# A change to a kernel

A Trainium2 kernel in raw Bass. Each change is traced through the code before it is run; then its result is given, and at the end why.

## The inputs

From the reference program:

~~~python
D_MODEL = 1024
BATCH = 1
SEQ = 512
DEPTH = 1
RET_HEADS = 4
RET_QK_DIM = 128
RET_V_DIM = 256
MLSTM_HEADS = 4
MLSTM_QK_DIM = 128
MLSTM_V_DIM = 256
CONV_WIDTH = 4
CHUNK = 128
ROPE_BASE = 10000.0
N_GROUPS = 4
EXPERTS_PER_GROUP = 8
N_EXPERTS = N_GROUPS * EXPERTS_PER_GROUP
TOP_K = 2
D_EXPERT = 512
MOE_BLOCK = 128
NORM_EPS = 1e-6
RET_QK = RET_HEADS * RET_QK_DIM
RET_V = RET_HEADS * RET_V_DIM
M_QK = MLSTM_HEADS * MLSTM_QK_DIM
M_V = MLSTM_HEADS * MLSTM_V_DIM
IN_SPLITS = (RET_QK, RET_QK, RET_V, RET_V, M_QK, M_QK, M_V, M_V, MLSTM_HEADS, MLSTM_HEADS, D_MODEL, D_MODEL)
D_IN = RET_QK * 2 + RET_V * 2 + M_QK * 2 + M_V * 2 + MLSTM_HEADS * 2 + D_MODEL * 2
kernel_name = "hybrid_retention_mlstm_hmoe"
_drawn_inputs = setup_inputs
def setup_inputs(seed: int = 0) -> dict:
    key = jax.random.key(seed)
    ks = jax.random.split(key, 24)
    L, D = DEPTH, D_MODEL
    def nrm(k, shape, scale):
        return jax.random.normal(k, shape, jnp.float32) * scale
    return {
        "x": nrm(ks[0], (BATCH, SEQ, D), 1.0),
        "norm_mix_w": 1.0 + nrm(ks[1], (L, D), 0.02),
        "w_in": nrm(ks[2], (L, D, D_IN), D ** -0.5),
        "ret_gn_w": 1.0 + nrm(ks[3], (L, RET_V), 0.02),
        "w_ret_branch": nrm(ks[4], (L, RET_V, D), RET_V ** -0.5),
        "mlstm_conv_w": nrm(ks[5], (L, CONV_WIDTH, 1, 2 * M_QK), CONV_WIDTH ** -0.5),
        "mlstm_conv_b": nrm(ks[6], (L, 2 * M_QK), 0.01),
        "b_igate": nrm(ks[7], (L, MLSTM_HEADS), 0.1),
        "b_fgate": jnp.linspace(3.0, 6.0, MLSTM_HEADS, dtype=jnp.float32)[None, :] + nrm(ks[8], (L, MLSTM_HEADS), 0.1),
        "mlstm_gn_w": 1.0 + nrm(ks[9], (L, M_V), 0.02),
        "w_mlstm_branch": nrm(ks[10], (L, M_V, D), M_V ** -0.5),
        "w_out": nrm(ks[11], (L, D, D), D ** -0.5),
        "norm_ffn_w": 1.0 + nrm(ks[12], (L, D), 0.02),
        "w_group": nrm(ks[13], (L, D, N_GROUPS), D ** -0.5),
        "b_group": nrm(ks[14], (L, N_GROUPS), 0.01),
        "w_expert_router": nrm(ks[15], (L, D, N_EXPERTS), D ** -0.5),
        "b_expert_router": nrm(ks[16], (L, N_EXPERTS), 0.01),
        "w_gate": nrm(ks[17], (L, N_EXPERTS, D, D_EXPERT), D ** -0.5),
        "w_up": nrm(ks[18], (L, N_EXPERTS, D, D_EXPERT), D ** -0.5),
        "w_down": nrm(ks[19], (L, N_EXPERTS, D_EXPERT, D), D_EXPERT ** -0.5),
        "norm_final_w": 1.0 + nrm(ks[20], (D,), 0.02),
    }
def setup_inputs(seed=0):
    import zlib
    import numpy as np
    out = dict(_drawn_inputs(seed))
    spreads = {}
    factors = {'ret_gn_w': 16.858,
     'mlstm_conv_b': 4.263,
     'b_igate': 64.0,
     'mlstm_gn_w': 10.724,
     'b_group': 16.979,
     'b_expert_router': 14.912,
     'norm_final_w': 8.726,
     'norm_ffn_w': 5.019}
    for name, (base, spread) in spreads.items():
        noise = np.random.default_rng([zlib.crc32(name.encode()), seed]).standard_normal(out[name].shape)
        drawn = base * np.exp(spread * noise) if base else spread * noise
        out[name] = jnp.asarray(drawn.astype(out[name].dtype))
    for name, factor in factors.items():
        out[name] = (out[name] * factor).astype(out[name].dtype)
    return out
~~~

## The kernel

This version passes the check below. Parts that the changes do not touch are left out, as marked.

~~~python
import concourse.bass as bass
from concourse import mybir
from contextlib import ExitStack
F32 = mybir.dt.float32
F32R = mybir.dt.float32r
F16 = mybir.dt.float16
I32 = mybir.dt.int32
ALU = mybir.AluOpType
ACT = mybir.ActivationFunctionType
AX = mybir.AxisListType
P = 128
T = 512
D = 1024
TT = T // P
KD = D // P
H = 4
DK = 128
DV = 256
DA = DV + 1
NE, NG, EG = 32, 4, 8
FE = 512
KF = FE // P
CAP = 64
ROUNDS = T // CAP
EPS = 1e-6
BIG = 1e30
COUNT_SHIFT = 1000
KB = 1024
C_RQ, C_RK, C_RV, C_RG = 0, 512, 1024, 2048
C_MQ, C_MK, C_MV, C_MO = 3072, 3584, 4096, 5120
C_IF, C_GR, C_GM = 6144, 6152, 7176
B_RQ, B_RK, B_RV, B_MQ, B_MK, B_MV, B_RG, B_GR, B_GM, B_MO, B_WR, B_WM, B_WO = 0, 1, 2, 4, 5, 6, 8, 10, 12, 14, 16, 18, 20
BLOCKS = 22
IN_COLS = [C_RQ, C_RK, C_RV, C_RV + 512, C_MQ, C_MK, C_MV, C_MV + 512, C_RG, C_RG + 512,
           C_GR, C_GR + 512, C_GM, C_GM + 512, C_MO, C_MO + 512]
CHANNEL_MAJOR = {B_MQ, B_MK, B_GR, B_GR + 1, B_GM, B_GM + 1, B_WR, B_WR + 1, B_WM, B_WM + 1}
MIX_PAIRS = 4 * BLOCKS
RING = 4
LEAD = RING - 1
MIX_RAW = 3
MOE_RAW = 12
E_PAIRS = 12
R_PAIRS = NE * E_PAIRS
K_IDENT = 0
K_RMASK = K_IDENT + P
K_NOTYET = K_RMASK + H * P
K_BEFORE = K_NOTYET + P
K_QDEC = K_BEFORE + P
K_SEL64 = K_QDEC + H * P
K_COS = K_SEL64 + CAP
K_SIN = K_COS + TT * 64
K_KDEC = K_SIN + TT * 64
K_SLOT = K_KDEC + H
K_PRIO = K_SLOT + CAP
K_TOK = K_PRIO + NE
K_SELH = K_TOK + 2 * TT
K_END = K_SELH + H * P
GAMMA = [1.0 - 2.0 ** (-5.0 - h) for h in range(H)]
def hybrid_block(nc, x, norm_mix_w, w_in, ret_gn_w, w_ret, conv_w, conv_b, b_i, b_f, mlstm_gn_w, w_mlstm, w_out,
                 norm_ffn_w, w_group, b_group, w_router, b_router, w_gate, w_up, w_down, norm_final_w, consts, out):
    ctx = ExitStack()
    with ctx:
        base = -(-nc.sbuf_base // 64) * 64
        def at(name, kib, shape, dt=F32):
            return nc.alloc_sbuf_tensor_at(name, shape, dt, offset=base + int(kib * KB))
        def sem(name):
            return ctx.enter_context(nc.semaphore(name))
# ... lines 68 to 116 left out
        us = at("us", 178.5, [P, KF, P])
        sg = at("sg", 180.5, [P, KF * CAP])
        hf = at("hf", 181.5, [P, KF * CAP])
        wrow = at("wrow", 184.5, [P, D])
        wrt = at("wrt", 188.5, [P, KD, 36])
        brt = at("brt", 189.75, [P, 36])
        rt = at("rt", 190, [P, 8, TT * NE])
        kc = at("kc", 194, [P, K_SELH])
        rest = 194 + (K_SELH * 4 + 63) // 64 * 64 / KB
        class Small:
            top = rest
        def small(name, shape, dt=F32):
            n = 1
            for s in shape[1:]:
                n *= s
            t = at(name, Small.top, shape, dt)
            Small.top += -(-n * 4 // 32) * 32 / KB
            return t
# ... lines 135 to 137 left out
        bif = small("bif", [H, 2])
        stat = small("stat", [P, 4, 16])
        rret = small("rret", [P, 16])
        ssq = small("ssq", [P, 16])
# ... lines 142 to 161 left out
        pj = ctx.enter_context(nc.psum_tensor("pj", [P, 4, 512], F32))
        cb = ctx.enter_context(nc.psum_tensor("cb", [P, 4, 512], F32))
        h_dram = nc.dram_tensor("h_scratch", [T, D], F32).ap()
        y_dram = nc.dram_tensor("y_scratch", [2 * T, D], F32).ap()
# ... lines 166 to 194 left out
        h2_ok, h2_out, h2T_ps, h2T_v, h2T_a = (sem(n) for n in (
            "h2_ready", "h2_in_dram", "h2_turned", "h2T_by_vector", "h2T_by_scalar"))
        lg_ps, e1_in, e1_ok, e2_in, e2_ok, hot_in, pos_ps, hot_ok, tab_ps, tab_ok, cnt_ok = (sem(n) for n in (
            "logits", "group_exponents", "group_exps", "expert_exponents", "expert_exps", "routed", "positions",
            "one_hot_ready", "table_in_psum", "table_ready", "counts_ready"))
# ... lines 200 to 209 left out
        def stage_of(st):
            if st < 2:
                return st, 0
            if st == R_PAIRS // 4 - 1:
                return 2, NE - 1
            kind = (st - 2) % 3
            return kind, 1 + (st - 2) // 3 - (kind == 2)
        def wait_pair_used(eng, r, i, t):
            used0 = 3 * BLOCKS + r * (3 * R_PAIRS // 4)
            if t < RING:
                if t < 3:
                    eng.wait_ge(pair_used, used0 - 3 + t + 1)
                elif isinstance(r, int):
                    eng.wait_ge(full[3], BLOCKS)
                else:
                    eng.wait_ge(y_f, r * NE)
                return
            st, j = divmod(t - RING, 4)
            if j < 3:
                eng.wait_ge(pair_used, used0 + 3 * st + j + 1 + i * 18)
            else:
                kind, e = stage_of(st)
                eng.wait_ge((g_f, u_f, y_f)[kind], r * NE + i * 2 + e + 1)
        def wait_mix_pair(eng, q):
            if q % 4 == 3:
                eng.wait_ge(full[3], q // 4 + 1)
            else:
                eng.wait_ge(pair_used, 3 * (q // 4) + q % 4 + 1)
        def moe_raw(t):
            m = t // 2
            return raw_moe[m % MOE_RAW][:, 2 * (t % 2):2 * (t % 2) + 2, :], m % MOE_RAW, m // MOE_RAW + 1
        LOADS = R_PAIRS // 2 // MOE_RAW
        @block.sync
        def _(sp):
# ... lines 244 to 251 left out
            def mix_chunk(n):
                b, half = divmod(n, 2)
                if b < B_WR:
                    w, c0 = w_in[0], IN_COLS[b]
                else:
                    w, c0 = (w_ret, w_mlstm, w_out)[(b - B_WR) // 2][0], 512 * (b % 2)
                if n >= MIX_RAW:
                    sp.wait_ge(wl_ok, 2 * (n - MIX_RAW) + 2)
                sp.dma_start(raw_mix[n % MIX_RAW][:, :, :],
                             w[512 * half:512 * (half + 1), c0:c0 + 512].rearrange("(k p) n -> p k n", p=P))\
                    .then_inc(raw_in[n % MIX_RAW], 16)
# ... lines 263 to 278 left out
            def moe_chunk(m, i, used):
                kind, e = stage_of(m // 2)
                e, half, s = i * 2 + e, m % 2, m % MOE_RAW
                if used is not None:
                    sp.wait_ge(wl_ok, used)
                if kind == 2:
                    wd = w_down[0][e] if isinstance(e, int) else w_down[0][bass.ds(e, 1)].rearrange("a f d -> (a f) d")
                    sp.dma_start(raw_moe[s][:, :, :].rearrange("p (f c) n -> p f (c n)", f=2),
                                 wd.rearrange("(p f) n -> p f n", f=KF)[:, 2 * half:2 * half + 2, :]).then_inc(moe_in[s], 16)
                else:
                    w = (w_gate, w_up)[kind][0]
                    wg = w[e] if isinstance(e, int) else w[bass.ds(e, 1)].rearrange("a f d -> (a f) d")
                    sp.dma_start(raw_moe[s][:, :, :],
                                 wg.rearrange("(p k) n -> p k n", k=KD)[:, 4 * half:4 * half + 4, :]).then_inc(moe_in[s], 16)
            def round_chunks(r):
                last = R_PAIRS // 2 - MOE_RAW
                def used(m):
                    return r * R_PAIRS + (MIX_PAIRS + 2 * (m - MOE_RAW) + 2)
                if not isinstance(r, int):
                    for m in range(MOE_RAW):
                        moe_chunk(m, 0, used(m))
                with sp.Fori(0, last // MOE_RAW - 1, 1) as i:
                    for m in range(MOE_RAW, 2 * MOE_RAW):
                        moe_chunk(m, i, i * (2 * MOE_RAW) + used(m))
                for m in range(last, last + MOE_RAW):
                    moe_chunk(m, 0, used(m))
            sp.wait_ge(mo_v, 8)
            moe_chunk(0, 0, None)
            moe_chunk(1, 0, None)
            sp.wait_ge(full[3], B_WO)
            for m in range(2, 6):
                moe_chunk(m, 0, None)
            sp.wait_ge(mgl_ok, KD)
            moe_chunk(6, 0, None)
            moe_chunk(7, 0, None)
            sp.wait_ge(full[3], BLOCKS)
            for m in range(8, MOE_RAW):
                moe_chunk(m, 0, None)
            round_chunks(0)
            sp.wait_ge(cnt_ok, 1)
            most = sp.value_load(cnt[0:1, 0:1], min_val=0, max_val=T)
            with sp.Fori(1, ROUNDS, 1) as r:
                with sp.If(most > r * CAP):
                    round_chunks(r)
            sp.wait_ge(scat_ok, 1)
# ... lines 324 to 331 left out
        def _(pe):
            def turn(o, i, k=P):
                return nc.tensor.transpose(o, i, kc[0:k, K_IDENT:K_IDENT + k])
# ... lines 335 to 347 left out
            def mix_half(b, j, half, ah, al):
# ... lines 349 to 351 left out
                for i in (2 * half, 2 * half + 1):
# ... lines 353 to 355 left out
                    for kk in range(2):
                        k = 2 * j + kk
                        if b in CHANNEL_MAJOR:
                            ops = ((wh[:, s, kk, cols], ah[:, k, :]), (wh[:, s, kk, cols], al[:, k, :]), (wl[:, s, kk, cols], ah[:, k, :]))
                        else:
                            ops = ((ah[:, k, cols], wh[:, s, kk, :]), (al[:, k, cols], wh[:, s, kk, :]), (ah[:, k, cols], wl[:, s, kk, :]))
                        for n, (lhsT, rhs) in enumerate(ops):
# ... lines 363 to 367 left out
            def ret_scores(c, h):
                i, cs = 4 * c + h, slice(c * P, (c + 1) * P)
                if i == 0:
                    pe.wait_ge(rqT_ok, TT)
                    pe.wait_ge(rkT_ok, TT)
                    pe.wait_ge(gb_ok, H)
                elif i >= 2:
                    pe.wait_ge(r_out, i - 1)
                nc.tensor.matmul(cb[:, i % 2, 0:P], rkT[:, h, cs], rqT[:, h, cs], start=True, stop=True).then_inc(r_s, 1)
            def ret_products(c, h):
                i, cs, hv = 4 * c + h, slice(c * P, (c + 1) * P), slice(h * DV, (h + 1) * DV)
                pe.wait_ge(r_st, i + 1)
                m = nc.tensor.matmul(cb[:, i % 2, P:P + DV], st[:, i % 2, :], rvo[:, c, hv], start=True, stop=c == 0)
                if c > 0:
                    pe.wait_ge(r_R, i - 3)
                    m = nc.tensor.matmul(cb[:, i % 2, P:P + DV], rqT[:, h, cs], Rst[:, h, :], start=False, stop=True)
                if c < TT - 1:
                    if i >= 2:
                        pe.wait_ge(r_R, i - 1)
                    m = nc.tensor.matmul(cb[:, 2 + i % 2, 0:DV], rkn[:, c, h * P:(h + 1) * P], rvo[:, c, hv], start=True, stop=True)
                m.then_inc(r_o, 1)
            def ml_scores(c, h):
                i, cs = 4 * c + h, slice(c * P, (c + 1) * P)
                if i == 0:
                    pe.wait_ge(r_out, 16)
                    pe.wait_ge(r_R, 12)
                    pe.wait_ge(mqk_ok, 8)
                elif i >= 2:
                    pe.wait_ge(m_h, i - 1)
                    pe.wait_ge(m_C, min(i - 1, 12))
                nc.tensor.matmul(cb[:, i % 2, 0:P], mkT[:, h, cs], mqT[:, h, cs], start=True, stop=True)
                turn(cb[:, 2 + i % 2, 0:P], mkT[:, h, cs]).then_inc(m_s, 1)
            def ml_products(c, h):
                i, cs = 4 * c + h, slice(c * P, (c + 1) * P)
                pe.wait_ge(m_st, i + 1)
                m = nc.tensor.matmul(cb[:, i % 2, P:P + DA], st[:, i % 2, :], mva[:, c, h, :], start=True, stop=c == 0)
                if c > 0:
                    pe.wait_ge(m_C, i - 3)
                    pe.wait_ge(wq_ok, H)
                    m = nc.tensor.matmul(cb[:, i % 2, P:P + DA], gbc[:, h, cs], Cst[:, h, :], start=False, stop=True)
                pe.wait_ge(m_wk, i + 1)
                if c < TT - 1:
                    m = nc.tensor.matmul(cb[:, 2 + i % 2, P:P + DA], wk[:, i % 2, :], mva[:, c, h, :], start=True, stop=True)
                m.then_inc(m_o, 1)
            def turn_out(n, src):
                if n == 0:
                    pe.wait_ge(m_h, 16)
                    pe.wait_ge(ret_ok, 16)
                elif n >= 4:
                    pe.wait_ge(tr_l, n - 3)
                if n in (8, 12):
                    pe.wait_ge(hm_ok, (n - 4) // 4)
                for t in range(TT):
                    m = turn(cb[:, n % 4, t * P:(t + 1) * P], src(t, n % KD))
                m.then_inc(tr_ps, 1)
            for b in range(BLOCKS):
                act = (hTh, hTl) if b < B_WR else (retTh, retTl) if b < B_WM else (mixTh, mixTl) if b < B_WO else (mrgTh, mrgTl)
                if b == B_RK:
                    pe.wait_ge(gwl_ok, 2)
# ... lines 427 to 480 left out
            for k in range(KD):
                if k == 0:
                    pe.wait_ge(tr_l, 2 * KD)
                if k < TT:
                    pe.wait_ge(h2_ok, TT)
                else:
                    pe.wait_ge((h2T_v, h2T_a)[k % 2], (k - 4) // 2 + 1)
                for t in range(TT):
# ... lines 489 to 500 left out
            for t in range(TT + 1):
                for t2 in range(min(t + 1, TT)):
                    w_ = kc[:, K_BEFORE:K_BEFORE + P] if t2 == t else onesq[:, :]
                    m = nc.tensor.matmul(pj[:, 1, t * NE:(t + 1) * NE], w_, rt[:, 0, t2 * NE:(t2 + 1) * NE], start=t2 == 0, stop=t2 == min(t, TT - 1))
            m.then_inc(pos_ps, 1)
            def weights_pair(r, i, t, lhs, banks, first, last):
                pe.wait_ge(wl_ok, r * R_PAIRS + i * 24 + (MIX_PAIRS + t + 1))
                one = banks[0] == banks[1]
                for kk in range(2):
                    for n, w_ in enumerate((wh, wl)):
                        m = nc.tensor.matmul(pj[:, banks[kk], :], lhs(kk), w_[:, t % RING, kk, :],
                                             start=first and n == 0 and not (one and kk == 1),
                                             stop=last and n == 1 and not (one and kk == 0))
                return m
            def turn_x(E, par, n):
                if E is not None:
                    pe.wait_ge(xl_ok, E)
                pe.wait_ge(gat[par], n * 16 + 16)
                pe.sem_inc(pe_past, 1)
                for k in range(KD):
                    m = turn(cb[:, 0, k * CAP:(k + 1) * CAP], xg[:, par, k * P:(k + 1) * P], CAP)
                m.then_inc(xT_ps, 1)
            def gate_or_up(r, i, E, par, t, up):
                if not up:
                    pe.wait_ge(xl_ok, E + 1)
                if not isinstance(E, int) or E > 0:
                    pe.wait_ge((gs_ok, us_ok)[up], E)
                for j in range(4):
                    m = weights_pair(r, i, t + j, lambda kk: xsp[par][:, 2 * j + kk, :], (up, up), j == 0, j == 3)
                    m.then_inc((g_f, u_f)[up] if j == 3 else pair_used, 1)
            def turn_gu(E, par):
                pe.wait_ge(gs_ok, E + 1)
                pe.wait_ge(us_ok, E + 1)
                pe.wait_ge(hf_ok, E + 1)
                for a in range(2):
                    for f in range(KF):
                        m = nc.tensor.matmul(cb[:, 1, (a * KF + f) * CAP:(a * KF + f + 1) * CAP], us[:, f, :] if a else gs[:, par, f, :],
                                             kc[:, K_SEL64:K_SEL64 + CAP], start=True, stop=True)
                m.then_inc(gt_ps, 1)
            def down(r, i, E, t):
                pe.wait_ge(hl_ok, E + 1)
                pe.wait_ge(yo_ok, E + 1)
                for j in range(4):
                    m = weights_pair(r, i, t + j, lambda kk: hsp[:, j, :], (2, 3), j == 0, j == 3)
                    m.then_inc(y_f if j == 3 else pair_used, 1)
            def moe_round(r):
                E0, n0 = r * NE, r * (NE // 2)
                pe.wait_ge(hot_ok, r + 1)
                for e in range(NE):
                    for t in range(TT):
                        m = nc.tensor.matmul(cb[0:CAP, 2, 2 * e:2 * e + 2], hot[:, t, e, :], val[:, t, e, :], start=t == 0, stop=t == TT - 1)
                m.then_inc(tab_ps, 1)
                turn_x(None if isinstance(r, int) else E0, 0, n0)
                gate_or_up(r, 0, E0, 0, 0, 0)
                turn_x(E0 + 1, 1, n0)
                gate_or_up(r, 0, E0, 0, 4, 1)
                def expert(i, e, par, t, last):
                    E = E0 + i * 2 + e
                    gate_or_up(r, i, E, par, t, 0)
                    turn_gu(E - 1, 1 - par)
                    if not last:
                        turn_x(E + 1, 1 - par, n0 + i + (e + 1) // 2)
                    gate_or_up(r, i, E, par, t + 4, 1)
                    down(r, i, E - 1, t + 8)
                with pe.Fori(0, NE // 2 - 1, 1) as i:
                    expert(i, 1, 1, 8, False)
                    expert(i, 2, 0, 20, False)
                expert(0, NE - 1, 1, 8 + E_PAIRS * (NE - 2), True)
                turn_gu(E0 + NE - 1, 1)
                down(r, 0, E0 + NE - 1, R_PAIRS - 4)
            moe_round(0)
            pe.wait_ge(cnt_ok, 1)
            most = pe.value_load(cnt[0:1, 0:1], min_val=0, max_val=T)
            with pe.Fori(1, ROUNDS, 1) as r:
                with pe.If(most > r * CAP):
                    moe_round(r)
        @block.scalar
        def _(act):
            chain = [0]
            def own(ins):
                chain[0] += 1
                ins.then_inc(a_own, 1)
                act.wait_ge(a_own, chain[0])
            def mix_head(q):
                n = q // 2
                act.wait_ge(raw_in[n % MIX_RAW], 16 * (n // MIX_RAW + 1))
                if q >= RING:
                    wait_mix_pair(act, q - RING)
                nc.scalar.activation(wh[:, q % RING, :, :], raw_mix[n % MIX_RAW][:, 2 * (q % 2):2 * (q % 2) + 2, :], ACT.Copy).then_inc(wh_ok, 1)
            def root(n, width):
                act.wait_ge(var_ok, n + 1)
                nc.scalar.activation(stat[:, 1, 0:width], stat[:, 0, 0:width], ACT.Sqrt).then_inc(root_ok, 1)
            act.wait_ge(x_in, 16)
            for t in range(TT):
# ... lines 595 to 606 left out
            def bank_copy(b, i, dst):
                act.wait_ge(full[i], b + 1)
                nc.scalar.activation(dst, pj[:, i, :], ACT.Copy).then_inc(free[i], 1)
            def ret_output(i):
                c, h = divmod(i, 4)
                act.wait_ge(r_o, i + 1)
                if i >= 1:
                    act.wait_ge(r_out, i)
                nc.scalar.activation(rsq[:, :], cb[:, i % 2, P:P + DV], ACT.Square, accum_out=ssq[:, i:i + 1])
                nc.scalar.activation(rvo[:, c, h * DV:(h + 1) * DV], cb[:, i % 2, P:P + DV], ACT.Copy).then_inc(r_out, 1)
            def ml_output(i):
                c, h = divmod(i, 4)
                act.wait_ge(m_rc, i + 1)
                nc.scalar.activation(mva[:, c, h, 0:DV], cb[:, i % 2, P:P + DV], ACT.Copy, scale=rden[:, i % 2:i % 2 + 1]).then_inc(m_h, 1)
            def out_head(n):
                act.wait_ge(tr_ps, n + 1)
                if n == KD:
                    wait_mix_pair(act, 4 * B_WR - 1)
                nc.scalar.activation((retTh, mixTh)[n // KD][:, n % KD, :], cb[:, n % 4, :], ACT.Identity, scale=vcol[:, 8 + n:9 + n]).then_inc(tr_h, 1)
            for b in range(BLOCKS + 1):
                p = b - 1
                for i in range(4):
# ... lines 629 to 644 left out
                    if p in (B_RG, B_RG + 1):
                        n = 4 * (p - B_RG) + i
                        act.wait_ge(full[i], p + 1)
                        if n >= 2:
                            act.wait_ge(ret_ok, 2 * (n - 1))
                        nc.scalar.activation(rsg[:, n % 2, :], pj[:, i, :], ACT.Sigmoid).then_inc(rg_s, 1)
                    if p in (B_GR, B_GR + 1, B_GM, B_GM + 1):
                        dst, ct = (mrg, 4 * (p - B_GR) + i) if p < B_GM else (sgm, 4 * (p - B_GM) + i)
                        act.wait_ge(full[i], p + 1)
                        if p == B_GR and i == 0:
                            act.wait_ge(ret_ok, 16)
                        nc.scalar.activation(dst[:, ct, :], pj[:, i, :], ACT.Sigmoid).then_inc(free[i], 1)
                    if p in (B_MO, B_MO + 1):
                        n = 4 * (p - B_MO) + i
                        act.wait_ge(full[i], p + 1)
                        if n == 0:
                            act.wait_ge(tr_ps, KD)
                        if n >= 2:
                            act.wait_ge(mo_v, n - 1)
                        nc.scalar.activation(msg[:, n % 2, :], pj[:, i, :], ACT.Sigmoid).then_inc(free[i], 1)
                    if p in (B_WM, B_WM + 1):
                        ct = 4 * (p - B_WM) + i
                        act.wait_ge(mg_ok, ct + 1)
                        if ct == 0:
                            wait_mix_pair(act, 4 * B_WM - 1)
                        nc.scalar.activation(mrgTh[:, ct, :], mrg[:, ct, :], ACT.Copy).then_inc(mgh_ok, 1)
                if b == BLOCKS:
                    break
                if b == B_RV:
                    act.wait_ge(g_ps, 1)
                    nc.scalar.activation(grow[:, 0, :], cb[0:H, 3, :], ACT.Identity, bias=bif[:, 0:1]).then_inc(grow_a, 1)
                    nc.scalar.activation(grow[:, 1, :], cb[32:32 + H, 3, :], ACT.Copy).then_inc(grow_a, 1)
                    act.wait_ge(f_abs, 1)
                    own(nc.scalar.activation(grow[:, 2, :], grow[:, 2, :], ACT.Exp, scale=-1.0))
                    nc.scalar.activation(grow[:, 2, :], grow[:, 2, :], ACT.Ln, bias=1.0).then_inc(f_log, 1)
                if b == B_MQ:
                    act.wait_ge(gex_in, 1)
                    nc.scalar.activation(gex[:, :, :], gex[:, :, :], ACT.Exp).then_inc(gex_ok, 1)
                if b == B_RG:
                    ret_output(15)
                    root(1, 16)
                for j in range(4):
                    q = 4 * b + j
                    i = 4 * (b - B_MQ) + j
                    if 0 < i < 16:
                        ret_output(i - 1)
                    i = 4 * (b - B_RG) + j
                    if 0 < i < 17:
                        ml_output(i - 1)
                    if q + LEAD < MIX_PAIRS:
                        mix_head(q + LEAD)
                    if b == B_RV + 1:
                        act.wait_ge(rkT_ps, j + 1)
                        nc.scalar.activation(rkT[:, :, j * P:(j + 1) * P], cb[:, j, :].rearrange("p (h l) -> p h l", h=H), ACT.Copy).then_inc(rkT_ok, 1)
                        for h in ((), (0,), (1,), (2, 3))[j]:
                            act.wait_ge(gb_ps, h + 1)
                            nc.scalar.activation(gbc[:, h, :], cb[:, h, :], ACT.Copy).then_inc(gb_ok, 1)
                    if b == B_MQ:
                        act.wait_ge(dt_in, j + 1)
                        nc.scalar.activation(dT[:, j, :], dT[:, j, :], ACT.Exp, scale=-1.0).then_inc(dt_ok, 1)
                        for c in range(TT):
                            m = nc.scalar.activation(gbc[:, j, c * P:(c + 1) * P], gbc[:, j, c * P:(c + 1) * P], ACT.Exp, scale=-1.0,
                                                     bias=gcol[:, 3, 4 * j + c:4 * j + c + 1])
                        m.then_inc(wint_ok, 1)
                    if b in (B_MQ + 1, B_MK + 1):
                        n = 4 * (b - B_MQ - 1) + j
                        dst = (mqT, mkT)[n // 4]
                        act.wait_ge(free[j], b)
                        nc.scalar.activation(dst[:, j, :], convx[:, j, 3:3 + T], ACT.Identity, scale=vcol[:, 56 + n:57 + n], bias=vcol[:, 24 + n:25 + n]).then_inc(conv_a, 1)
                        act.wait_ge(conv_v, n + 1)
                        if n >= 1:
                            act.wait_ge(mqk_ok, n)
                        nc.scalar.activation(csg[:, :], dst[:, j, :], ACT.Sigmoid).then_inc(conv_s, 1)
                    if B_RG <= b < B_GM:
                        i = 4 * (b - B_RG) + j
                        act.wait_ge(m_s, i + 1)
                        if i >= 2:
                            act.wait_ge(m_o, i - 1)
                        nc.scalar.activation(wk[:, i % 2, :], cb[:, 2 + i % 2, 0:P], ACT.Copy, scale=gex[:, 1, i:i + 1]).then_inc(m_wk, 1)
                    if b in (B_MO + 1, B_MO + 2):
                        n = 4 * (b - B_MO - 1) + j
                        act.wait_ge(mo_v, n + 1)
                        h = 2 * (b - B_MO - 1)
                        for a in range(2):
                            m = nc.scalar.activation(rsq[:, :], mva[:, j, h + a, 0:DV], ACT.Square, accum_out=ssq[:, 4 * (h + a) + j:4 * (h + a) + j + 1])
                            if a == 0:
                                own(m)
                        m.then_inc(sq_ok, 1)
                        act.wait_ge(sq_ok, TT + n + 1)
                    if b in (B_GM, B_GM + 1):
                        out_head(4 * (b - B_GM) + j)
                    if b in (B_WR, B_WR + 1):
                        out_head(8 + 4 * (b - B_WR) + j)
                    if b in (B_MO + 1, B_MO + 2) and j == 3:
                        root(2 + b - B_MO - 1, 8)
            for t in range(TT):
                act.wait_ge(free[t], BLOCKS)
                nc.scalar.activation(h2[:, t, :], x2[:, t, :], ACT.Square, accum_out=ssq[:, t:t + 1]).then_inc(sq_ok, 1)
            root(4, TT)
            for t in range(TT):
                act.wait_ge(h2_ok, t + 1)
                act.dma_start(h_dram[t * P:(t + 1) * P, :], h2[:, t, :]).then_inc(h2_out, 16)
            act.dma_start(wrow[:, :], norm_final_w.rearrange("(a d) -> a d", a=1).to_broadcast([P, D])).then_inc(wr_in, 16)
            for k in range(1, KD, 2):
                act.wait_ge(h2T_ps, k + 1)
                nc.scalar.activation(h2T[:, k, :], cb[:, k % 4, :], ACT.Copy).then_inc(h2T_a, 1)
            act.wait_ge(e1_in, 1)
            nc.scalar.activation(rt[:, 5, 0:TT * NG], rt[:, 5, 0:TT * NG], ACT.Exp).then_inc(e1_ok, 1)
            act.wait_ge(e2_in, 1)
            nc.scalar.activation(rt[:, 6, 0:TT], rt[:, 6, 0:TT], ACT.Exp).then_inc(e2_ok, 1)
            def head(r, i, t):
                src, s, loads = moe_raw(t)
                act.wait_ge(moe_in[s], r * (16 * LOADS) + i * 16 + 16 * loads)
                wait_pair_used(act, r, i, t)
                nc.scalar.activation(wh[:, t % RING, :, :], src, ACT.Copy).then_inc(wh_ok, 1)
            def x_head(E, par):
                act.wait_ge(xT_ps, E + 1)
                nc.scalar.activation(xsp[par][:, :, 0:CAP], cb[:, 0, :].rearrange("p (k n) -> p k n", k=KD), ACT.Copy).then_inc(xh_ok, 1)
            def gate_copy(E, par):
                act.wait_ge(g_f, E + 1)
                nc.scalar.activation(gs[:, par, :, :], pj[:, 0, :].rearrange("p (m f) -> p f m", f=KF), ACT.Copy).then_inc(gs_ok, 1)
            def gate_sigmoid(E):
                act.wait_ge(gt_ps, E + 1)
                nc.scalar.activation(sg[:, :], cb[:, 1, 0:KF * CAP], ACT.Sigmoid).then_inc(sg_ok, 1)
            def hidden_head(E):
                act.wait_ge(hf_ok, E + 2)
                nc.scalar.activation(hsp[:, :, 0:CAP], hf[:, :].rearrange("p (f n) -> p f n", f=KF), ACT.Copy).then_inc(hh_ok, 1)
            def y_tails(E):
                act.wait_ge(y_f, E + 1)
                act.wait_ge(yo_ok, E + 1)
                nc.scalar.activation(yb[:, :].rearrange("p (a n) -> p a n", a=2), pj[CAP:P, 2:4, :], ACT.Copy).then_inc(yb_ok, 1)
            def moe_round(r):
                E0 = r * NE
                for t in range(LEAD):
                    head(r, 0, t)
                x_head(E0, 0)
                for t in range(8):
                    head(r, 0, t + LEAD)
                    if t == 4:
                        gate_copy(E0, 0)
                        x_head(E0 + 1, 1)
                def expert(i, e, par, t, last):
                    E = E0 + i * 2 + e
                    for s in range(E_PAIRS):
                        head(r, i, t + s + LEAD)
                        if s == 4:
                            gate_copy(E, par)
                            gate_sigmoid(E - 1)
                        if s == 5 and not last:
                            x_head(E + 1, 1 - par)
                        if s == 5:
                            hidden_head(E - 1)
                    y_tails(E - 1)
                with act.Fori(0, NE // 2 - 1, 1) as i:
                    expert(i, 1, 1, 8, False)
                    expert(i, 2, 0, 20, False)
                expert(0, NE - 1, 1, 8 + E_PAIRS * (NE - 2), True)
                head(r, 0, R_PAIRS - 1)
                gate_sigmoid(E0 + NE - 1)
                hidden_head(E0 + NE - 1)
                y_tails(E0 + NE - 1)
            moe_round(0)
            act.wait_ge(cnt_ok, 1)
            most = act.value_load(cnt[0:1, 0:1], min_val=0, max_val=T)
            with act.Fori(1, ROUNDS, 1) as r:
                with act.If(most > r * CAP):
                    moe_round(r)
            for t in range(TT):
                act.wait_ge(x3_ok, t + 1)
                nc.scalar.activation(yin[0][:, t, :], x2[:, t, :], ACT.Square, accum_out=ssq[:, t:t + 1]).then_inc(sq_ok, 1)
            root(5, TT)
        @block.vector
        def _(dve):
            chain = [0]
            def own(ins):
                chain[0] += 1
                ins.then_inc(v_own, 1)
                dve.wait_ge(v_own, chain[0])
            V = nc.vector
            def mix_tail(q):
                dve.wait_ge(wh_ok, q + 1)
                n = q // 2
                V.tensor_tensor(wl[:, q % RING, :, :], raw_mix[n % MIX_RAW][:, 2 * (q % 2):2 * (q % 2) + 2, :],
                                wh[:, q % RING, :, :].bitcast(F32), ALU.subtract).then_inc(wl_ok, 1)
            def rstd(n, squares, width, dim):
                v, s, y, z = (stat[:, a, 0:width] for a in range(4))
                V.tensor_scalar(v, squares, 1.0 / dim, EPS, ALU.mult, ALU.add).then_inc(var_ok, 1)
                dve.wait_ge(root_ok, n + 1)
                own(V.reciprocal(y, s))
                own(V.tensor_tensor(z, y, y, ALU.mult))
                dve.wait_ge(var_ok, n + 1)
                own(V.tensor_tensor(z, z, v, ALU.mult))
                own(V.tensor_scalar(z, z, -0.5, 1.5, ALU.mult, ALU.add))
                own(V.tensor_tensor(y, y, z, ALU.mult))
            dve.wait_ge(sq_ok, TT)
            rstd(0, ssq[:, 0:TT], TT, D)
            for t in range(TT):
                V.tensor_scalar(xs0[:, t, :], xt[:, t, :], stat[:, 2, t:t + 1], None, ALU.mult).then_inc(xs_ok, 1)
            dve.wait_ge(vT, 1)
            V.tensor_copy(vcol[:, :], cb[:, 3, 0:64]).then_inc(vC, 1)
            dve.wait_ge(vC, 1)
            for k in range(KD):
                dve.wait_ge(hTh_ok, k + 1)
                V.scalar_tensor_tensor(hTl[:, k, :], cb[:, k % 4, :], vcol[:, k:k + 1], hTh[:, k, :].bitcast(F32), ALU.mult, ALU.subtract).then_inc(hTl_ok, 1)
                if k in (1, 3, 5):
                    mix_tail(k // 2)
            for a in range(2):
                dve.wait_ge(gwh_ok, a + 1)
                V.tensor_tensor(wgl[:, :, 32 * a:32 * a + H], wgr[:, :, H * a:H * a + H], wgh[:, :, 32 * a:32 * a + H].bitcast(F32), ALU.subtract).then_inc(gwl_ok, 1)
            def rotate(t, src, done):
                if done:
# ... lines 856 to 868 left out
            def rq_turned(t):
                dve.wait_ge(rqT_ps, t + 1)
                V.tensor_tensor(rqT[:, :, t * P:(t + 1) * P], cb[:, t, :].rearrange("p (h l) -> p h l", h=H),
                                kc[:, K_QDEC:K_QDEC + H * P].rearrange("p (h l) -> p h l", h=H), ALU.mult).then_inc(rqT_ok, 1)
            def ret_masked(i):
                dve.wait_ge(r_s, i + 1)
                V.tensor_tensor(st[:, i % 2, :], cb[:, i % 2, 0:P], kc[:, K_RMASK + (i % 4) * P:K_RMASK + (i % 4 + 1) * P], ALU.mult).then_inc(r_st, 1)
            def ret_state(i):
                c, h = divmod(i, 4)
                if c == TT - 1:
                    return
                dve.wait_ge(r_o, i + 1)
                if c == 0:
                    V.tensor_copy(Rst[:, h, :], cb[:, 2 + i % 2, 0:DV]).then_inc(r_R, 1)
                else:
                    V.scalar_tensor_tensor(Rst[:, h, :], Rst[:, h, :], GAMMA[h] ** P, cb[:, 2 + i % 2, 0:DV], ALU.mult, ALU.add).then_inc(r_R, 1)
            def ml_weighted(i):
                c, h = divmod(i, 4)
                dve.wait_ge(m_s, i + 1)
                V.tensor_tensor(st[:, i % 2, :], cb[:, i % 2, 0:P], dT[:, h, c * P:(c + 1) * P], ALU.mult).then_inc(m_st, 1)
# ... lines 889 to 901 left out
            def out_tail(n):
                dve.wait_ge(tr_h, n + 1)
                V.scalar_tensor_tensor((retTl, mixTl)[n // KD][:, n % KD, :], cb[:, n % 4, :], vcol[:, 8 + n:9 + n],
                                       (retTh, mixTh)[n // KD][:, n % KD, :].bitcast(F32), ALU.mult, ALU.subtract).then_inc(tr_l, 1)
            for b in range(BLOCKS + 1):
# ... lines 907 to 942 left out
                if b == B_RV:
                    dve.wait_ge(grow_a, 2)
                    own(V.tensor_scalar(grow[:, 1, :], grow[:, 1, :], bif[:, 1:2], None, ALU.add))
                    V.scalar_tensor_tensor(grow[:, 2, :], grow[:, 1, :], -1.0, grow[:, 1, :], ALU.mult, ALU.max).then_inc(f_abs, 1)
                    dve.wait_ge(f_log, 1)
# ... lines 948 to 969 left out
                if b == B_RG:
                    dve.wait_ge(r_out, 16)
                    rstd(1, ssq[:, :], 16, DV)
                    own(V.tensor_copy(rret[:, :], stat[:, 2, :]))
                    dve.wait_ge(gex_ok, 1)
                for j in range(4):
# ... lines 976 to 1026 left out
                    if b in (B_MO + 1, B_MO + 2) and j == 3:
# ... lines 1028 to 1030 left out
                        for t in range(TT):
                            for a in range(2):
                                hv = mva[:, t, 2 * half + a, 0:DV]
                                m = V.tensor_scalar(hv, hv, stat[:, 2, 4 * a + t:4 * a + t + 1], None, ALU.mult)
                        m.then_inc(hm_ok, 1)
                if b == B_RV:
# ... lines 1037 to 1040 left out
            for t in range(TT):
                V.scalar_tensor_tensor(h2[:, t, :].rearrange("q (k p) -> q k p", k=KD), x2[:, t, :].rearrange("q (p k) -> q k p", k=KD), stat[:, 2, t:t + 1],
                                       wrow[:, :].rearrange("q (p k) -> q k p", k=KD), ALU.mult, ALU.mult).then_inc(h2_ok, 1)
            for k in range(0, KD, 2):
                dve.wait_ge(h2T_ps, k + 1)
                V.tensor_copy(h2T[:, k, :], cb[:, k % 4, :]).then_inc(h2T_v, 1)
            def tiles(a, n):
                return rt[:, a, 0:TT * n].rearrange("p (t n) -> p t n", n=n)
            def first_best(score, best, n, a_, b_):
                x_, y_ = tiles(a_, n), rt[:, b_, 0:TT]
                own(V.tensor_tensor(x_, score, best.unsqueeze(2).to_broadcast([P, TT, n]), ALU.is_equal))
                own(V.tensor_tensor(x_, x_, kc[:, K_PRIO + NE - n:K_PRIO + NE].unsqueeze(1).to_broadcast([P, TT, n]), ALU.mult))
                own(V.reduce_max(y_, x_, AX.X))
                own(V.tensor_tensor(x_, x_, y_.unsqueeze(2).to_broadcast([P, TT, n]), ALU.is_equal))
            dve.wait_ge(lg_ps, 1)
            own(V.tensor_tensor(lg[:, :, :], pj[:, 0, 0:TT * 36].rearrange("p (t n) -> p t n", n=36), brt[:, :].unsqueeze(1).to_broadcast([P, TT, 36]), ALU.add))
            gl, el = lg[:, :, 0:NG], lg[:, :, NG:36]
            gmax = rt[:, 7, 0:TT]
            own(V.reduce_max(gmax, gl, AX.X))
            V.tensor_tensor(tiles(5, NG), gl, gmax.unsqueeze(2).to_broadcast([P, TT, NG]), ALU.subtract).then_inc(e1_in, 1)
            first_best(gl, gmax, NG, 3, 4)
            own(V.tensor_scalar(tiles(3, NG), tiles(3, NG), -1.0, BIG, ALU.add, ALU.mult))
            own(V.tensor_tensor(el.rearrange("p t (g e) -> p t g e", g=NG), el.rearrange("p t (g e) -> p t g e", g=NG),
                                tiles(3, NG).unsqueeze(3).to_broadcast([P, TT, NG, EG]), ALU.add))
            m1, m2 = rt[:, 7, 8:8 + TT], rt[:, 7, 16:16 + TT]
            own(V.reduce_max(m1, el, AX.X))
            first_best(el, m1, NE, 1, 4)
            own(V.scalar_tensor_tensor(el, tiles(1, NE), -2 * BIG, el, ALU.mult, ALU.add))
            own(V.reduce_max(m2, el, AX.X))
            V.tensor_tensor(rt[:, 6, 0:TT], m2, m1, ALU.subtract).then_inc(e2_in, 1)
            first_best(el, m2, NE, 2, 4)
            V.tensor_tensor(rt[:, 0, :], rt[:, 1, :], rt[:, 2, :], ALU.add).then_inc(hot_in, 1)
            dve.wait_ge(e1_ok, 1)
            gw, ee, dd = rt[:, 7, 24:24 + TT], rt[:, 6, 0:TT], rt[:, 7, 32:32 + TT]
            own(V.reduce_sum(gw, tiles(5, NG), AX.X))
            dve.wait_ge(e2_ok, 1)
            own(V.tensor_scalar(dd, ee, 1.0, None, ALU.add))
            own(V.tensor_tensor(dd, dd, gw, ALU.mult))
            own(V.reciprocal(slotw[:, 0, :], dd))
            V.tensor_tensor(slotw[:, 1, :], slotw[:, 0, :], ee, ALU.mult)
            for t in range(TT):
                V.tensor_scalar(val[:, t, :, 0], rt[:, 2, t * NE:(t + 1) * NE], 0.0, kc[:, K_TOK + t:K_TOK + t + 1], ALU.mult, ALU.add)
                own(V.tensor_scalar(val[:, t, :, 1], rt[:, 2, t * NE:(t + 1) * NE], float(T), kc[:, K_TOK + TT + t:K_TOK + TT + t + 1], ALU.mult, ALU.add))
            dve.wait_ge(pos_ps, 1)
            own(V.scalar_tensor_tensor(pv[:, :, :], pj[:, 1, 0:TT * NE].rearrange("p (t e) -> p t e", e=NE), float(COUNT_SHIFT), tiles(0, NE), ALU.add, ALU.mult))
            own(V.reduce_max(rt[:, 7, 40:41], pj[:, 1, TT * NE:(TT + 1) * NE], AX.X))
            V.tensor_copy(cnt[:, :], rt[0:1, 7, 40:41]).then_inc(cnt_ok, 1)
            dve.sem_inc(hf_ok, 1)
            dve.sem_inc(yo_ok, 1)
            def tail(r, i, t):
                src, s, loads = moe_raw(t)
                dve.wait_ge(wh_ok, r * R_PAIRS + i * 24 + (MIX_PAIRS + t + 1))
                V.tensor_tensor(wl[:, t % RING, :, :], src, wh[:, t % RING, :, :].bitcast(F32), ALU.subtract).then_inc(wl_ok, 1)
            def x_tail(E, par):
                dve.wait_ge(xh_ok, E + 1)
                V.tensor_tensor(xsp[par][:, :, CAP:P], cb[:, 0, :].rearrange("p (k n) -> p k n", k=KD), xsp[par][:, :, 0:CAP].bitcast(F32), ALU.subtract).then_inc(xl_ok, 1)
            def up_copy(E):
                dve.wait_ge(u_f, E + 1)
                V.tensor_copy(us[:, :, :], pj[:, 1, :].rearrange("p (m f) -> p f m", f=KF)).then_inc(us_ok, 1)
            def hidden(E):
                dve.wait_ge(sg_ok, E + 1)
                V.tensor_tensor(sg[:, :], cb[:, 1, 0:KF * CAP], sg[:, :], ALU.mult).then_inc(hq_ok, 1)
                dve.wait_ge(hq_ok, E + 1)
                V.tensor_tensor(hf[:, :], cb[:, 1, KF * CAP:2 * KF * CAP], sg[:, :], ALU.mult).then_inc(hf_ok, 1)
            def hidden_tail(E):
                dve.wait_ge(hh_ok, E + 1)
                V.tensor_tensor(hsp[:, :, CAP:P], hf[:, :].rearrange("p (f n) -> p f n", f=KF), hsp[:, :, 0:CAP].bitcast(F32), ALU.subtract).then_inc(hl_ok, 1)
            def y_sum(E, par):
                dve.wait_ge(yb_ok, E + 1)
                dve.wait_ge(out_ok, E + 1)
                V.tensor_tensor(yo[:, par, :].rearrange("p (a n) -> p a n", a=2), pj[0:CAP, 2:4, :], yb[:, :].rearrange("p (a n) -> p a n", a=2), ALU.add).then_inc(yo_ok, 1)
            def moe_round(r):
                E0, n0 = r * NE, r * (NE // 2)
                if not isinstance(r, int):
                    dve.wait_ge(out_ok, E0 + 2)
                    dve.wait_ge(it_ok, r)
                    V.tensor_scalar(iot[:, :], iot[:, :], float(CAP), None, ALU.add).then_inc(it_ok, 1)
                    dve.wait_ge(it_ok, r + 1)
                else:
                    V.tensor_copy(iot[:, :], kc[:, K_SLOT:K_SLOT + CAP]).then_inc(it_ok, 1)
                    dve.wait_ge(it_ok, 1)
                for t in range(TT):
                    m = V.tensor_tensor(hot[:, t, :, :], pv[:, t, :].unsqueeze(2).to_broadcast([P, NE, CAP]),
                                        iot[:, :].unsqueeze(1).to_broadcast([P, NE, CAP]), ALU.is_equal)
                m.then_inc(hot_ok, 1)
                for t in range(LEAD):
                    tail(r, 0, t)
                dve.wait_ge(tab_ps, r + 1)
                ptab = cb[0:CAP, 2, 0:2 * NE].rearrange("p (e a) -> p e a", a=2)
                V.tensor_scalar(tok_tab[:, :], ptab[:, :, 0], 1024.0, None, ALU.add)
                V.tensor_scalar(dst_tab[:, :], ptab[:, :, 1], 2048.0, None, ALU.add).then_inc(tab_ok, 1)
                x_tail(E0, 0)
                for t in range(8):
                    tail(r, 0, t + LEAD)
                    if t == 4:
                        x_tail(E0 + 1, 1)
                up_copy(E0)
                def expert(i, e, par, t, last):
                    E = E0 + i * 2 + e
                    for s in range(E_PAIRS):
                        tail(r, i, t + s + LEAD)
                        if s == 4:
                            hidden(E - 1)
                        if s == 5:
                            if not last:
                                x_tail(E + 1, 1 - par)
                            hidden_tail(E - 1)
                        if s == 7:
                            up_copy(E)
                    y_sum(E - 1, 1 - par)
                with dve.Fori(0, NE // 2 - 1, 1) as i:
                    expert(i, 1, 1, 8, False)
                    expert(i, 2, 0, 20, False)
                expert(0, NE - 1, 1, 8 + E_PAIRS * (NE - 2), True)
                tail(r, 0, R_PAIRS - 1)
                hidden(E0 + NE - 1)
                hidden_tail(E0 + NE - 1)
                y_sum(E0 + NE - 1, 1)
            moe_round(0)
            most = dve.value_load(cnt[0:1, 0:1], min_val=0, max_val=T)
            with dve.Fori(1, ROUNDS, 1) as r:
                with dve.If(most > r * CAP):
                    moe_round(r)
            dve.wait_ge(wr_in, 32)
            for t in range(TT):
                dve.wait_ge(y_in[t], 32)
                own(V.scalar_tensor_tensor(x2[:, t, :], yin[0][:, t, :], slotw[:, 0, t:t + 1], x2[:, t, :], ALU.mult, ALU.add))
                V.scalar_tensor_tensor(x2[:, t, :], yin[1][:, t, :], slotw[:, 1, t:t + 1], x2[:, t, :], ALU.mult, ALU.add).then_inc(x3_ok, 1)
            dve.wait_ge(sq_ok, 5 * TT)
            rstd(5, ssq[:, 0:TT], TT, D)
            for t in range(TT):
                V.scalar_tensor_tensor(x2[:, t, :], x2[:, t, :], stat[:, 2, t:t + 1], wrow[:, :], ALU.mult, ALU.mult).then_inc(fin_ok, 1)
        @block.gpsimd
        def _(pool):
            pool.memset(onesq[:, :], 1.0).then_inc(zero_ok, 1)
            pool.sem_inc(out_ok, 2)
            pool.wait_ge(hTl_ok, KD)
            pool.memset(wgh[:, :, :].bitcast(F32), 0.0).then_inc(zero_ok, 1)
            pool.memset(convx[:, :, 0:3], 0.0)
            pool.memset(mva[:, :, :, DV:DA], 1.0)
            pool.memset(wgl[:, :, :].bitcast(F32), 0.0).then_inc(zero_ok, 1)
            pool.wait_ge(lg_ps, 1)
            pool.memset(xg[:, :, :], 0.0).then_inc(zero_ok, 1)
            pool.wait_ge(h2_out, 16 * TT)
            pool.wait_ge(zero_ok, 4)
            def gather(E, e, par, n):
                if n is not None:
                    pool.wait_ge(xT_ps, E - 1)
                pool.sem_inc(pool_past, 1)
                pool.tensor_copy(tok_now[:, par:par + 1], tok_tab[:, e:e + 1] if isinstance(e, int) else tok_tab[:, bass.ds(e, 1)]).then_inc(tok_c, 1)
                pool.wait_ge(tok_c, E + 1)
                pool.sem_inc(pool_past, 1)
                pool.indirect_dma_start(xg[:, par, :], None, h_dram, bass.IndirectOffsetOnAxis(ap=tok_now[:, par:par + 1], axis=0),
                                        bounds_check=T - 1, oob_is_err=False).then_inc(gat[par], 16)
            def scatter(E, e, par):
                pool.wait_ge(yo_ok, E + 2)
                pool.sem_inc(pool_past, 1)
                pool.tensor_copy(dst_now[:, par:par + 1], dst_tab[:, e:e + 1] if isinstance(e, int) else dst_tab[:, bass.ds(e, 1)]).then_inc(dst_c, 1)
                pool.wait_ge(dst_c, E + 1)
                pool.sem_inc(pool_past, 1)
                pool.indirect_dma_start(y_dram, bass.IndirectOffsetOnAxis(ap=dst_now[:, par:par + 1], axis=0), yo[:, par, :], None,
                                        bounds_check=2 * T - 1, oob_is_err=False).then_inc(sca, 16)
                pool.wait_ge(sca, E * 16 + 16)
                pool.sem_inc(out_ok, 1)
            def moe_round(r):
                E0 = r * NE
                pool.wait_ge(tab_ok, r + 1)
                gather(E0, 0, 0, None)
                gather(E0 + 1, 1, 1, None)
                with pool.Fori(0, NE // 2 - 1, 1) as i:
                    gather(E0 + i * 2 + 2, i * 2 + 2, 0, 0)
                    scatter(E0 + i * 2, i * 2, 0)
                    gather(E0 + i * 2 + 3, i * 2 + 3, 1, 0)
                    scatter(E0 + i * 2 + 1, i * 2 + 1, 1)
                scatter(E0 + NE - 2, NE - 2, 0)
                scatter(E0 + NE - 1, NE - 1, 1)
            moe_round(0)
            pool.wait_ge(cnt_ok, 1)
            most = pool.value_load(cnt[0:1, 0:1], min_val=0, max_val=T)
            with pool.Fori(1, ROUNDS, 1) as r:
                with pool.If(most > r * CAP):
                    moe_round(r)
            pool.sem_inc(scat_ok, 1)
def constants():
    import numpy as np
    f = np.float32
    k = np.zeros((P, K_END), f)
    m, l = np.arange(P)[:, None], np.arange(P)[None, :]
    k[:, K_IDENT:K_IDENT + P] = m == l
    for h in range(H):
        g = GAMMA[h]
        k[:, K_RMASK + h * P:K_RMASK + (h + 1) * P] = (m <= l) * f(g ** -float(P))
        k[h, K_SELH + h * P:K_SELH + (h + 1) * P] = 1
        k[:, K_QDEC + h * P:K_QDEC + (h + 1) * P] = (g ** (l + 1.0)).astype(f)
        k[:, K_KDEC + h] = (g ** (P - 1.0 - m[:, 0]) * DK ** -0.5).astype(f)
    k[:, K_NOTYET:K_NOTYET + P] = np.where(m > l, f(BIG), f(0))
    k[:, K_BEFORE:K_BEFORE + P] = m < l
    k[:, K_SEL64:K_SEL64 + CAP] = (m % CAP) == l[:, :CAP]
    freq = (f(1.0) / (f(10000.0) ** (np.arange(0, DK, 2, dtype=f) / f(DK)))).astype(f)
    ang = np.arange(T, dtype=f)[:, None] * freq[None, :]
    for t in range(TT):
        k[:, K_COS + 64 * t:K_COS + 64 * (t + 1)] = np.cos(ang[t * P:(t + 1) * P])
        k[:, K_SIN + 64 * t:K_SIN + 64 * (t + 1)] = np.sin(ang[t * P:(t + 1) * P])
        k[:, K_TOK + t] = np.arange(P) + t * P - 1024
        k[:, K_TOK + TT + t] = np.arange(P) + t * P - 2048
    k[:, K_SLOT:K_SLOT + CAP] = np.arange(CAP) + COUNT_SHIFT
    k[:, K_PRIO:K_PRIO + NE] = NE - np.arange(NE)
    return k
_INS = ['x', 'norm_mix_w', 'w_in', 'ret_gn_w', 'w_ret_branch', 'mlstm_conv_w', 'mlstm_conv_b', 'b_igate', 'b_fgate',
        'mlstm_gn_w', 'w_mlstm_branch', 'w_out', 'norm_ffn_w', 'w_group', 'b_group', 'w_expert_router',
        'b_expert_router', 'w_gate', 'w_up', 'w_down', 'norm_final_w']
def kernel(**inputs):
    import numpy as _np
    import concourse.bacc as _bacc
    from concourse import mybir as _mybir
    from concourse.bass_utils import run_bass_kernel_spmd as _run
    nc = _bacc.Bacc("TRN2", target_bir_lowering=False, num_devices=1)
    arrays, args = {}, []
    for name in _INS:
        a = _np.ascontiguousarray(inputs[name])
        arrays[f"in_{name}_dram"] = a
        args.append(nc.dram_tensor(f"in_{name}_dram", a.shape, _mybir.dt.from_np(a.dtype), kind="ExternalInput").ap())
    arrays["in_consts_dram"] = constants()
    args.append(nc.dram_tensor("in_consts_dram", arrays["in_consts_dram"].shape, F32, kind="ExternalInput").ap())
    args.append(nc.dram_tensor("out_0_dram", (1, T, D), F32, kind="ExternalOutput").ap())
    hybrid_block(nc, *args)
    r = _run(nc, [arrays], core_ids=[0])
    return r.results[0]["out_0_dram"]
~~~

## The check

Each version is built for the chip and then run in the instruction-level simulator with its race detector on. The run must end, and the outputs must be finite and agree with the reference within bounds. A version can fail by a data race, a semaphore race, a deadlock, NaN or inf, wrong values, a read of memory that it has not written, or a refusal by the build. The simulator fills memory that was never written with NaN and refuses most reads of bytes that still belong to an earlier tile. The race detector takes semaphore waits and drains, with what follows from them, as order. Queue order serves between TensorE's matmuls and transposes, except in the row-tile case below; on another engine it does not order a compute instruction's write after an earlier compute instruction's read, whatever the distance. It also counts as data races, when nothing orders them, two engines on one PSUM bank and 32-partition quadrant, reads included; two matmuls from different row tiles of one tiling mode into one bank and quadrant; and two Pool instructions in which different Q7 cores both read or both write the same 16 partitions, the cores being counted from each operand's start partition. A wait on an engine's compute instruction covers its earlier compute instructions. Most reads of SBUF or PSUM bytes last written under another tensor's name are refused, padding included.

## Change 1, to the kernel above

~~~diff
--- before.py
+++ after.py
@@ -752,6 +752,8 @@
             nc.scalar.activation(rt[:, 5, 0:TT * NG], rt[:, 5, 0:TT * NG], ACT.Exp).then_inc(e1_ok, 1)
             act.wait_ge(e2_in, 1)
             nc.scalar.activation(rt[:, 6, 0:TT], rt[:, 6, 0:TT], ACT.Exp).then_inc(e2_ok, 1)
+            act.wait_ge(e2_ok, 1)
+            nc.scalar.activation(stat[:, 1, 0:TT], rt[:, 6, 0:TT], ACT.Sigmoid)
             def head(r, i, t):
                 src, s, loads = moe_raw(t)
                 act.wait_ge(moe_in[s], r * (16 * LOADS) + i * 16 + 16 * loads)
@@ -1205,15 +1207,15 @@
             def moe_round(r):
                 E0 = r * NE
                 pool.wait_ge(tab_ok, r + 1)
-                gather(E0, 0, 0, None)
-                gather(E0 + 1, 1, 1, None)
-                with pool.Fori(0, NE // 2 - 1, 1) as i:
-                    gather(E0 + i * 2 + 2, i * 2 + 2, 0, 0)
+                for e in range(4):
+                    gather(E0 + e, e, e % 2, None if e < 2 else 0)
+                with pool.Fori(0, NE // 2 - 2, 1) as i:
                     scatter(E0 + i * 2, i * 2, 0)
-                    gather(E0 + i * 2 + 3, i * 2 + 3, 1, 0)
+                    gather(E0 + i * 2 + 4, i * 2 + 4, 0, 0)
                     scatter(E0 + i * 2 + 1, i * 2 + 1, 1)
-                scatter(E0 + NE - 2, NE - 2, 0)
-                scatter(E0 + NE - 1, NE - 1, 1)
+                    gather(E0 + i * 2 + 5, i * 2 + 5, 1, 0)
+                for e in range(NE - 4, NE):
+                    scatter(E0 + e, e, e % 2)
             moe_round(0)
             pool.wait_ge(cnt_ok, 1)
             most = pool.value_load(cnt[0:1, 0:1], min_val=0, max_val=T)
~~~

### Trace

1. The diff, hunk by hunk.
   - Scalar queue, after the second router Exp: adds `act.wait_ge(e2_ok, 1)` and a Sigmoid that reads `rt[:, 6, 0:TT]` and writes `stat[:, 1, 0:TT]`, with no increment.
   - Pool queue, head of `moe_round`: gathers 0 to 3 now precede the loop, where only 0 and 1 did. This touches `tok_now`, `xg`, `gat`, `tok_c` and `xT_ps`.
   - Pool loop: 14 trips instead of 15. Each trip is scatter 2i, gather 2i+4, scatter 2i+1, gather 2i+5.
   - Pool tail: scatters 28 to 31, where it had 30 and 31.

2. The Sigmoid's input. `rt[:, 6, 0:TT]` is written by Vector in `V.tensor_tensor(rt[:, 6, 0:TT], m2, m1, ALU.subtract).then_inc(e2_in, 1)`, then by Scalar's Exp, which increments `e2_ok`. Can the Sigmoid read before the Exp lands? The added wait needs `e2_ok` at 1, and the Exp is its only printed increment, so the read follows that write. No cycle arises either, since the Exp is already queued ahead. Vector's `ee` reads the same bytes, but two SBUF reads do not conflict. Every later printed write to `rt` goes to slots 2, 4, 7 or 0, not 6.

3. The Sigmoid's output. `stat[:, 1, 0:4]` is the root slot `s` of `rstd`. Is Vector still reading the square roots of normalisation 4 when it is overwritten? The read is `own(V.reciprocal(y, s))`, and `own` makes Vector wait for `v_own`. The `rstd` call for n=4 itself falls in left-out lines, but `root(4, TT)` is printed on Scalar, and the `h2` instructions that use `stat[:, 2, ...]` follow it. The instruction that carries `e2_in` is issued after those waits, and Scalar waited for `e2_in` before the Exp. That orders the reciprocal's read before the new write. The earlier write by `root(4)` is also behind it, through `root_ok`, Vector and `e2_in`.

4. The other end of that slot: `root(5, TT)` writes `stat[:, 1, 0:4]` again. Scalar queue order alone would not be enough to claim completion. `root` first waits for `var_ok` at 6. Vector issues that increment only after `dve.wait_ge(sq_ok, 5 * TT)`, which counts Scalar squares issued long after the Sigmoid, and a wait on an engine's compute instruction covers its earlier compute instructions. The write is ordered, and the reciprocal of `rstd(5)` waits for `root_ok` at 6, so it sees roots and not sigmoids. Slots 0, 2 and 3 are untouched.

5. Legality of the new operation: SBUF fp32 in and out, four columns on 128 partitions, on Scalar. The Trainium skill (ScalarE: Activation LUTs) says functions come in table sets and that the compiler places a load where a different set is needed, so the extra function costs time only. The result is finite and is read by nobody.

6. Gather coverage. Before the loop: 0, 1, 2, 3. Trip 0: 4 and 5. Trip 7: 18 and 19. Trip 13: 30 and 31. That is all 32 once, in ascending order. Scatters: trip 0 does 0 and 1, trip 13 does 26 and 27, the tail does 28 to 31. The largest table column is 13*2+5 = 31, inside `tok_tab`'s NE columns. Parities hold: 2i+4 on 0, 2i+5 on 1, tail `e % 2`.

7. Counter values. `pool.wait_ge(tok_c, E + 1)` expects gathers in ascending order; gather 3 gives 4 and gather 4 gives 5, whether or not a scatter stands between. `dst_c` at E+1 and `sca` at E*16+16 likewise follow ascending scatters. In a later round E0 = 32r, and 32 increments per round keep all three exact.

8. Does the earlier gather 3 overwrite `xg[:, 1, :]` before PE has turned expert 1? `gather` waits `xT_ps` at E-1 when n is not None. For E=2 that is 1 (`turn_x` for expert 0 done), for E=3 it is 2, for E=4 it is 3. The increment sits on the last transpose, so the reads are complete. The prologue passes n=0 for e of 2 and 3, so the wait is present there.

9. `tok_now[:, par]` and `gat[par]`. Gather 2 rewrites `tok_now[:, 0]` while DMA 0 might still read its offsets? `turn_x` for expert 0 waited `gat[0]` at 16, and `xT_ps` at 1 follows it; DMA 0 has landed. The Trainium skill (DMA: Bandwidth & Descriptors) warns that two DMAs in flight on one semaphore can mix their counts; here each parity has at most one outstanding, so 16, 32, 48 each come from a single gather.

10. Deadlock, first trips. Gathers 2 and 3 need `turn_x` 0 and 1, both in PE's prologue, which need only gathers 0 and 1 plus Scalar and Vector splits. Scatter 0 needs `yo_ok` at 2: one preset plus `y_sum(0)`, which needs `down(0)` in expert 1. Expert 1 calls `turn_x` 2 first, needing `gat[0]` at 32, issued before scatter 0. So scatter 0 is reachable.

11. Middle trip. Gather 2i+4 waits for `turn_x` 2i+2, issued in expert 2i+1 ahead of `down(2i)`; scatter 2i already waited for that down's sum, so this wait is met at once. Gather 2i+5 stands likewise behind scatter 2i+1. PE first needs gather 2i+4 in expert 2i+3, while scatter 2i depends only on expert 2i+1. `y_sum(E)` waits `out_ok` at E+1, so `y_sum(2)` needs 3, two presets plus scatter 0; scatter 0 does not depend on it. No cycle.

12. Last trip and tail. Gather 31 waits `xT_ps` at E0+30, which `turn_x` 29 gives in expert 28. Scatter 28 needs `y_sum(28)` in expert 29, whose `turn_x` 30 has gather 30 in the last trip. Scatters 29 to 31 follow sums 29 to 31, each asking `out_ok` from scatters already done.

13. Round change. Vector waits `out_ok` at E0+2 before rebuilding the tables; that is two presets plus all scatters of earlier rounds, and every gather of those rounds was issued before the final scatter. The ungated gathers 0 and 1 come after `tab_ok`, and the old `xg` contents were consumed before sums 30 and 31. A skipped round leaves all counters alone.

14. Weighing. No access or counter loses its ordering, and the numbers computed are unchanged. The riskiest new access is the early refill of `xg[:, 1, :]` by gather 3, closed by `pool.wait_ge(xT_ps, E - 1)`; next is the write to `stat[:, 1, 0:TT]`, closed by the wait on `e2_in`. The left-out allocations are the residual doubt. The forecast is that the version passes.

Verdict before the run: it passes the check (chance of passing: 94 in 100).

### Result

The version passed the check.

## Why change 1 passed

A near version failed with a data race:

~~~text
RaceCondition: Single-core race (core 0)
WRITE(sg_113) without proper synchronization with prior op READ(h2_108) that updates h2_in_dram to 64, but this WRITE only waited on h2_in_dram >= 0. The prior op is SDMA packets on HWDGE queue of Activation (qActDynamicHW) engines 0,1,2,3,4,5,6,7,8,9,10,11,12,13,14,15 (#3 on engine 0).
Prior Instruction I-5494 : ACT DMACopy wait:S[h2_ready]>=4 out=[dt.float32@h_scratch_set+393216:[[1024, 128], [1, 1024]]] in=[dt.float32@h2_108_set+3072:[[4096, 128], [1, 1024]]] queue=qActDynamicHW mode=Copy oob_is_err=True cce_op=AluOpType.bypass single_packet=False ant_dge_precooked=True  update:S[h2_in_dram]+=16
[cut]
~~~

From that version to this one:

~~~diff
--- before.py
+++ after.py
@@ -754,5 +754,5 @@
             nc.scalar.activation(rt[:, 6, 0:TT], rt[:, 6, 0:TT], ACT.Exp).then_inc(e2_ok, 1)
             act.wait_ge(e2_ok, 1)
-            nc.scalar.activation(sg[:, 0:TT], rt[:, 6, 0:TT], ACT.Sigmoid)
+            nc.scalar.activation(stat[:, 1, 0:TT], rt[:, 6, 0:TT], ACT.Sigmoid)
             def head(r, i, t):
                 src, s, loads = moe_raw(t)
~~~

The place that could most easily have broken is the destination of the new Sigmoid. The near version differs only there: it wrote `sg[:, 0:TT]`. The message shows that write meeting the read of `h2_108` by a Scalar-queue DMA, the copy at offset 3072 that raises `h2_in_dram` to 64, while the write had waited only for 0. So `sg` shares bytes with `h2`; the allocation of `h2` is not printed.

Scalar starts those copies with `act.dma_start(h_dram[t * P:(t + 1) * P, :], h2[:, t, :]).then_inc(h2_out, 16)` and never waits for `h2_out`. The rule, from the DMA skill page, is that only the full completion count shows a DMA done; neither issuing it earlier nor `e2_ok` does.

In the passing kernel the first write to `sg` is `gate_sigmoid`. It is protected because Pool waits `pool.wait_ge(h2_out, 16 * TT)` before the gathers, and `gat`, PE and `gt_ps` follow.

This version writes `stat[:, 1, 0:TT]`, placed by `small` above `kc`, with `top` only growing. Its earlier reader, the reciprocal, is behind `e2_in`; its next writer, `root(5, TT)`, waits for `var_ok` at 6.

The moved gathers keep `pool.wait_ge(xT_ps, E - 1)`, so each `xg` half is turned before it is refilled.

On a chip. No chip run of this version is shown, and a pass in the simulator leaves that open.

The trace in hindsight. Steps 3 and 4 decided the Sigmoid, step 8 the early gathers. Recounted, the figures stand: 32 gathers and 32 scatters, `sq_ok` 4 + 8 + 4 + 4 = 20, gather 31 waiting for E0+30. The trace tested the timing of `stat` but never asked which other buffer could share its bytes or whether a DMA still read them, the fault of the near version; step 14 left this as "The left-out allocations are the residual doubt", and the run settles it for the simulator. Step 3 rested on the left-out `rstd` call for normalisation 4.

To carry over. When an instruction is added whose result nobody reads, check which buffers share the bytes it writes and whether a DMA issued earlier on the same queue may still be reading them, since issuing it earlier does not show that it is done; a wait for its full semaphore count does.
